# Two-layer trunk: differential attention, retention, pooling mixer and gated convolutional MLP

A Trainium2 kernel in Tile, and a series of changes to it. Each change is traced through the code, then its result is given.

Each of two layers multiplies normalised tokens by w_in, runs attention, retention and pooling on the results, projects them with w_out, and then runs the gated MLP. Weights arrive by DMA into three raw tiles and are split on ScalarE and VectorE into float32r high and low halves, six slots each (the last three w_out units of a layer go to tag "U" instead), so that every product with them is three TensorE matmuls summed in PSUM. PSUM is divided into four "m" banks, two "s", one "b" and one "o", while SBUF tags such as "U", "gain" and "ch3" are reused for different tensors within a layer. Semaphores and slot waits follow from the recorded reads and writes of each tile. Priorities set by at() and the ordering edges of mm() and busy steer the schedule.

## The inputs

The reference program's inputs, by name, type and shape:

~~~text
x: float32 [1, 512, 1024]
norm_mix_pre: float32 [2, 1024]
norm_mix_post: float32 [2, 1024]
w_in: float32 [2, 1024, 2560]
lambda_q1: float32 [2, 64]
lambda_k1: float32 [2, 64]
lambda_q2: float32 [2, 64]
lambda_k2: float32 [2, 64]
diff_subln: float32 [2, 128]
ret_norm: float32 [2, 256]
pool_w: float32 [2, 4, 64, 64]
pool_scale: float32 [2, 256]
w_out: float32 [2, 1024, 1024]
norm_mlp_pre: float32 [2, 1024]
norm_mlp_post: float32 [2, 1024]
w_up: float32 [2, 1024, 5632]
conv_w: float32 [2, 3, 5632]
conv_b: float32 [2, 5632]
w_down: float32 [2, 2816, 1024]
~~~

## The kernel

This version passes the check below.

~~~python
import math
from collections import deque
from contextlib import ExitStack, contextmanager
import numpy as np
import concourse.bass as bass
import concourse.tile as tile
from concourse import mybir
from concourse._compat import with_exitstack
F32 = mybir.dt.float32
F32R = mybir.dt.float32r
I32 = mybir.dt.int32
AF = mybir.ActivationFunctionType
ALU = mybir.AluOpType
AX = mybir.AxisListType
PSUM = bass.MemoryType.PSUM
ORDER = mybir.DependencyInfo(mybir.DependencyClass.NoSync, mybir.DependencyReason.SCHED_ONLY)
P = 128
D = 1024
S = 512
DEPTH = 2
NT = S // P
KC = D // P
DFF = 2816
NFF = DFF // P
NG = NFF // 2
HD = 4
EPS = 1e-6
RSQRT_MAGIC = float(0x5F3759DF - (1 << 31))
NEG = -1.0e30
NW = 6
NRAW = 3
_CONST_PARTS = [
    ("ident", 128), ("mask", 128), ("decay", 512), ("xi", 128), ("zeta", 4), ("bm", 4),
    ("cosa", 32), ("sina", 32), ("cosr", 64), ("sinr", 64), ("cd", 1), ("winv", 2), ("fix", 32),
]
_CONST_AT = {}
_n = 0
for _k, _w in _CONST_PARTS:
    _CONST_AT[_k] = (_n, _n + _w)
    _n += _w
NCONST = _n
_PAR_PARTS = [("conv", 44 * 4), ("gmix", 8), ("gmlp", 8), ("subln", 1), ("retn", 2), ("pools", 2), ("pw", 256)]
_PAR_AT = {}
_n = 0
for _k, _w in _PAR_PARTS:
    _PAR_AT[_k] = (_n, _n + _w)
    _n += _w
NPAR = _n
def _constants():
    c = np.zeros((P, NCONST), np.float32)
    def put(name, a):
        lo, hi = _CONST_AT[name]
        c[:, lo:hi] = np.asarray(a, np.float64).reshape(P, hi - lo).astype(np.float32)
    idx = np.arange(P)
    put("ident", np.eye(P))
    put("mask", np.where(idx[None, :] <= idx[:, None], 0.0, NEG))
    log_g = np.log(1.0 - 2.0 ** (-5.0 - np.arange(4)))
    diff = idx[None, :] - idx[:, None]
    dec = np.where(diff[:, None, :] >= 0, np.exp(np.maximum(diff, 0)[:, None, :] * log_g[None, :, None]), 0.0)
    kscale = 32.0 ** -0.5
    put("decay", dec * kscale)
    hd = idx // 32
    put("xi", np.exp((idx[None, :] + 1.0) * log_g[hd][:, None]))
    put("zeta", np.exp((P - 1.0 - idx[:, None]) * log_g[None, :]) * kscale)
    put("bm", (hd[:, None] == np.arange(4)[None, :]) * 1.0)
    put("cd", np.exp(P * log_g[hd])[:, None])
    pos = np.arange(S, dtype=np.float32)
    for name, rot, theta in (("a", 16, 500000.0), ("r", 32, 10000.0)):
        inv = np.float32(theta) ** (-np.arange(0, rot, 2, dtype=np.float32) / np.float32(rot))
        ang = (pos[:, None] * inv.astype(np.float32)[None, :]).astype(np.float32).astype(np.float64)
        half = rot // 2
        for f, fn in (("cos", np.cos), ("sin", np.sin)):
            t = fn(ang).reshape(NT, P, half).transpose(1, 0, 2)
            put(f + name, t)
    wins = np.array([[2, 4], [8, 16]])
    w_of = wins[:, idx // 64].T
    put("winv", 1.0 / w_of)
    t16 = np.arange(16)
    put("fix", w_of[:, :, None] / np.minimum(t16[None, None, :] + 1, w_of[:, :, None]))
    return c
@with_exitstack
def tile_trunk(ctx: ExitStack, tc: tile.TileContext, x, win, wout, wup, wdown, gpost, par, lam, const, out):
    nc = tc.nc
    te, ve, se, ge, sy = nc.tensor, nc.vector, nc.scalar, nc.gpsimd, nc.sync
    one = ctx.enter_context(tc.tile_pool(name="one", bufs=1))
    wp = ctx.enter_context(tc.tile_pool(name="wp", bufs=NW))
    rp = ctx.enter_context(tc.tile_pool(name="rp", bufs=NRAW))
    t4p = ctx.enter_context(tc.tile_pool(name="t4p", bufs=2))
    t2p = ctx.enter_context(tc.tile_pool(name="t2p", bufs=1))
    sp = ctx.enter_context(tc.tile_pool(name="sp", bufs=12))
    pp = ctx.enter_context(tc.tile_pool(name="pp", bufs=1, space=PSUM))
    uid = [0]
    def nm(s):
        uid[0] += 1
        return f"{s}_{uid[0]}"
    TAGS = {"m": ["m"] * 4, "x": ["s", "s", "b", "o"]}
    BUFS = {"m": 4, "s": 2, "b": 1, "o": 1}
    def bank(tag, shape=(P, 512)):
        return pp.tile(list(shape), F32, tag=tag, name=nm("ps_" + tag), bufs=BUFS[tag])
    ROLES = {"any": list(range(8)), "p0": [0, 1, 2], "p1": [3, 4], "aT": [5, 6], "on": [7]}
    turn = {r: 0 for r in ROLES}
    def t2(role="any", w=512):
        ring = ROLES[role]
        k = ring[turn[role] % len(ring)]
        turn[role] += 1
        return t2p.tile([P, w], F32, tag=f"t2_{k}", name=nm("t2"), padded_shape=[P, 512])
    def t4():
        return t4p.tile([P, D], F32, tag="t4", name=nm("t4"))
    def small(w):
        return sp.tile([P, w], F32, tag="sm", name=nm("sm"), padded_shape=[P, 16])
    def rot_tmp(w):
        return sp.tile([P, w], F32, tag="rt", name=nm("rt"), bufs=2, padded_shape=[P, 256])
    cst = one.tile([P, NCONST], F32, tag="cst", name="cst")
    def C(name):
        lo, hi = _CONST_AT[name]
        return cst[:, lo:hi]
    ident = C("ident")
    xs = one.tile([P, NT, D], F32, tag="xs", name="xs")
    hth = one.tile([P, KC, S], F32R, tag="hth", name="hth")
    htl = one.tile([P, KC, S], F32R, tag="htl", name="htl")
    units = []
    for l in range(DEPTH):
        for s in range(5):
            for j in range(4):
                units.append((win[l, s, j], ("in", l, j)))
        for k in range(KC):
            units.append((wout[l, k], ("out", l, k)))
        for g in range(NG):
            for j in range(4):
                units.append((wup[l, g, j], ("up", l, j)))
        for k in range(NFF):
            units.append((wdown[l, k], ("down", l, k)))
    NU = len(units)
    raws, halves = {}, {}
    state = {"dma": 0, "split": 0, "free": NW, "space": None}
    params = {}
    def load_params(l):
        t = one.tile([P, NPAR], F32, tag="par", name=nm("par"))
        se.dma_start(t, par[l])
        pr = {k: t[:, lo:hi] for k, (lo, hi) in _PAR_AT.items()}
        lam_init = 0.8 - 0.6 * math.exp(-0.3 * l)
        ws = one.tile([P, 8], F32, tag="ws", name=nm("ws"), bufs=2)
        ve.tensor_scalar(ws[:, 0:4], pr["subln"].to_broadcast([P, 4]), 1.0 - lam_init, None, op0=ALU.mult)
        ve.tensor_scalar(ws[:, 4:6], pr["retn"], 0.5, None, op0=ALU.mult)
        ve.tensor_copy(ws[:, 6:8], pr["pools"])
        pr["ws"] = ws
        lr, lp = rot_tmp(256), rot_tmp(128)
        se.dma_start(lr, lam[l:l + 1, :].to_broadcast([P, 256]))
        lv = lr.rearrange("p (a b d) -> p a b d", a=2, b=2)
        ve.tensor_tensor(out=lp.rearrange("p (a d) -> p a d", a=2), in0=lv[:, :, 0, :], in1=lv[:, :, 1, :], op=ALU.mult)
        ls = small(2)
        ve.tensor_reduce(ls, lp.rearrange("p (a d) -> p a d", a=2), axis=AX.X, op=ALU.add)
        le = small(2)
        se.activation(le, ls, AF.Exp)
        nl = one.tile([P, 1], F32, tag="nl", name=nm("nl"), bufs=2)
        ve.tensor_tensor(out=nl, in0=le[:, 1:2], in1=le[:, 0:1], op=ALU.subtract)
        ve.tensor_scalar(nl, nl, -lam_init, None, op0=ALU.add)
        pr["nlam"] = nl
        params[l] = pr
    def emit_dma():
        j = state["dma"]
        if j >= NU:
            return
        state["dma"] += 1
        r = rp.tile([P, D], F32, tag="raw", name=nm("raw"))
        sy.dma_start(r, units[j][0])
        raws[j] = r
    def emit_split():
        j = state["split"]
        if j >= NU:
            return False
        kind, l, i = units[j][1]
        if kind == "out" and i >= KC - 3:
            if state["space"] is None:
                return False
            n = 2 * (i - KC + 3)
            h, lo = state["space"][:, n, :], state["space"][:, n + 1, :]
        else:
            if state["free"] == 0:
                return False
            state["free"] -= 1
            h = wp.tile([P, D], F32R, tag="wh", name=nm("wh"))
            lo = wp.tile([P, D], F32R, tag="wl", name=nm("wl"))
        state["split"] += 1
        r = raws.pop(j)
        if kind == "down":
            se.copy(h, r)
            ve.tensor_tensor(out=lo, in0=r, in1=h.bitcast(F32), op=ALU.subtract)
        else:
            pr = params[l]
            if kind == "out":
                cuts = [(0, D, pr["ws"][:, i:i + 1])]
            else:
                g = pr["gmix" if kind == "in" else "gmlp"]
                cuts = [(c * 512, c * 512 + 512, g[:, 2 * i + c:2 * i + c + 1]) for c in range(2)]
            for a, b, sc in cuts:
                se.activation(h[:, a:b], r[:, a:b], AF.Copy, scale=sc)
                ve.scalar_tensor_tensor(lo[:, a:b], r[:, a:b], sc, h[:, a:b].bitcast(F32), op0=ALU.mult, op1=ALU.subtract)
        halves[j] = (h, lo)
        emit_dma()
        return True
    pending = deque()
    def release(j):
        assert j in halves
        del halves[j]
        kind, l, i = units[j][1]
        if kind != "out" or i < KC - 3:
            pending.append(2)
    def tick():
        for i in range(len(pending)):
            pending[i] -= 1
        while pending and pending[0] <= 0:
            pending.popleft()
            state["free"] += 1
        emit_split()
    STEP = 200
    clock = [10 * STEP]
    @contextmanager
    def at(p):
        old = tc.cur_priority
        tc.cur_priority = int(p)
        yield
        tc.cur_priority = old
    line = []
    def mm(*a, **k):
        r = te.matmul(*a, **k)
        if line:
            tc.add_manual_dep(r.ins, line[-1].ins.name, ORDER, reason="order of main groups")
        line.append(r)
        return r
    def main(fn, u):
        while u not in halves:
            assert emit_split()
        with at(clock[0]):
            fn()
            tick()
        clock[0] += STEP
    def rsqrt(ss, n, inv_n):
        w = small(4 * n)
        v, hv, y, t = (w[:, i * n:(i + 1) * n] for i in range(4))
        ve.tensor_scalar(v, ss, inv_n, EPS, op0=ALU.mult, op1=ALU.add)
        ve.tensor_scalar(hv, ss, 0.5 * inv_n, 0.5 * EPS, op0=ALU.mult, op1=ALU.add)
        ve.tensor_scalar(y.bitcast(I32), v.bitcast(I32), -0.5, RSQRT_MAGIC, op0=ALU.mult, op1=ALU.add)
        for _ in range(3):
            if n == 1:
                ve.tensor_scalar(t, y, y, hv, op0=ALU.mult, op1=ALU.mult)
                ve.tensor_scalar(y, t, 1.5, y, op0=ALU.subtract, op1=ALU.mult)
            else:
                ve.tensor_tensor(out=t, in0=y, in1=y, op=ALU.mult)
                ve.tensor_tensor(out=t, in0=t, in1=hv, op=ALU.mult)
                ve.scalar_tensor_tensor(y, t, 1.5, y, op0=ALU.subtract, op1=ALU.mult)
        return y
    def norm_token(t):
        ss = small(1)
        h = t4()
        se.activation(h, xs[:, t, :], AF.Square, accum_out=ss)
        r = rsqrt(ss, 1, 1.0 / D)
        se.activation(h, xs[:, t, :], AF.Copy, scale=r)
        return h
    def transpose_token(t, h, tags):
        for half in range(2):
            b = bank(tags[half])
            for c in range(4):
                kc = half * 4 + c
                te.transpose(b[:, c * P:(c + 1) * P], h[:, kc * P:(kc + 1) * P], ident)
            bv = b.rearrange("p (c q) -> p c q", c=4)
            dh = hth[:, half * 4:half * 4 + 4, t * P:(t + 1) * P]
            se.copy(dh, bv)
            ve.tensor_tensor(out=htl[:, half * 4:half * 4 + 4, t * P:(t + 1) * P], in0=bv, in1=dh.bitcast(F32), op=ALU.subtract)
    def finish_token(t, ys, gp):
        ss = small(2)
        yg = [t2(), t2()]
        for h in range(2):
            scr = t2()
            se.activation(scr, ys[h], AF.Square, accum_out=ss[:, h:h + 1])
        for h in range(2):
            ve.tensor_tensor(out=yg[h], in0=ys[h], in1=gp[:, h * 512:(h + 1) * 512], op=ALU.mult)
        s1 = small(1)
        ve.tensor_tensor(out=s1, in0=ss[:, 0:1], in1=ss[:, 1:2], op=ALU.add)
        r = rsqrt(s1, 1, 1.0 / D)
        for h in range(2):
            xh = xs[:, t, h * 512:(h + 1) * 512]
            ve.scalar_tensor_tensor(xh, yg[h], r, xh, op0=ALU.mult, op1=ALU.add)
    def load_gain(row):
        g = one.tile([P, D], F32, tag="gain", name=nm("gain"))
        se.dma_start(g, gpost[row:row + 1, :].to_broadcast([P, D]))
        return g
    def mm3(ps, lh, ll, rh, rl, start, stop):
        mm(ps, lhsT=lh, rhs=rh, start=start, stop=False)
        mm(ps, lhsT=lh, rhs=rl, start=False, stop=False)
        mm(ps, lhsT=ll, rhs=rh, start=False, stop=stop)
    def item_tok(ps, j, t, u):
        wh, wl = halves[u]
        for c in range(2):
            kc = 2 * j + c
            sl = slice(t * P, (t + 1) * P)
            mm3(ps, hth[:, kc, sl], htl[:, kc, sl], wh[:, c * 512:(c + 1) * 512], wl[:, c * 512:(c + 1) * 512],
                start=(kc == 0), stop=(kc == KC - 1))
    def item_feat(ps, j, ft, u, a=0, b=S):
        wh, wl = halves[u]
        for c in range(2):
            kc = 2 * j + c
            sl = slice(c * 512 + ft * P, c * 512 + (ft + 1) * P)
            mm3(ps[:, a:b], wh[:, sl], wl[:, sl], hth[:, kc, a:b], htl[:, kc, a:b], start=(kc == 0), stop=(kc == KC - 1))
    CHUNKS = {0: (1, range(0, 4)), 1: (2, range(4, 6)), 2: (3, range(6, 7)), 3: (4, range(7, 8))}
    def chunk_tiles(which):
        res = {}
        for w in which:
            tg, ks = CHUNKS[w]
            th = one.tile([P, len(ks), S], F32R, tag=f"ch{tg}", name=nm("ch"))
            tl = one.tile([P, len(ks), S], F32R, tag=f"cl{tg}", name=nm("cl"))
            for c, k in enumerate(ks):
                res[k] = (th, tl, c)
        return res
    def load_x(t):
        se.dma_start(xs[:, t, :], x[t * P:(t + 1) * P, :])
    se.dma_start(cst[:, 0:P], const[:, 0:P])
    load_x(0)
    load_x(1)
    emit_dma()
    se.dma_start(cst[:, P:], const[:, P:])
    load_params(0)
    emit_dma()
    emit_dma()
    load_x(2)
    load_x(3)
    for t in range(2):
        transpose_token(t, norm_token(t), (("s", "s"), ("b", "o"))[t])
    emit_split()
    emit_split()
    for t in (2, 3):
        transpose_token(t, norm_token(t), (("s", "s"), ("b", "o"))[t - 2])
    for _ in range(NW - 2):
        emit_split()
    unit = [0]
    q_order = (0, 1, 2, 3)
    for l in range(DEPTH):
        pr = params[l]
        u0 = unit[0]
        U = one.tile([P, 12 * 512], F32, tag="U", name=nm("U"))
        qT = U[:, 0:2048].rearrange("p (h s) -> p h s", h=4)
        kT = U[:, 2048:4096].rearrange("p (h s) -> p h s", h=4)
        vv = U[:, 4096:6144].rearrange("p (t f) -> p t f", t=4)
        vr = one.tile([P, NT, 256], F32, tag="U4", name=nm("vr"))
        sg = one.tile([P, 2, S], F32, tag="gain", name=nm("sg"))
        rtok = [one.tile([P, 2, 256], F32, tag=f"ch{3 + f}", name=nm("rtok")) for f in range(2)]
        pooled = [one.tile([P, S], F32, tag=f"cl{3 + f}", name=nm("pooled")) for f in range(2)]
        mixc = chunk_tiles([0, 1])
        def rope(src, groups, width, half, cos, sin):
            v = src.rearrange("p (g d) -> p g d", d=width)
            rot = v[:, :, 0:2 * half].rearrange("p g (s e) -> p g s e", s=2)
            n = groups * 2 * half
            shp = [P, groups, 2, half]
            ct, st = rot_tmp(n), rot_tmp(n)
            cv = ct.rearrange("p (g s e) -> p g s e", g=groups, s=2)
            sv = st.rearrange("p (g s e) -> p g s e", g=groups, s=2)
            cb = cos.unsqueeze(1).unsqueeze(1).to_broadcast(shp)
            sb = sin.unsqueeze(1).unsqueeze(1).to_broadcast(shp)
            ve.tensor_tensor(out=cv, in0=rot, in1=cb, op=ALU.mult)
            ve.tensor_tensor(out=sv, in0=rot, in1=sb, op=ALU.mult)
            ve.tensor_tensor(out=v[:, :, 0:half], in0=cv[:, :, 0, :], in1=sv[:, :, 1, :], op=ALU.subtract)
            ve.tensor_tensor(out=v[:, :, half:2 * half], in0=cv[:, :, 1, :], in1=sv[:, :, 0, :], op=ALU.add)
        cosa = C("cosa").rearrange("p (t e) -> p t e", t=NT)
        sina = C("sina").rearrange("p (t e) -> p t e", t=NT)
        cosr = C("cosr").rearrange("p (t e) -> p t e", t=NT)
        sinr = C("sinr").rearrange("p (t e) -> p t e", t=NT)
        def qk_done(ps, t, dst, scale):
            tok = t4()[:, 0:512]
            se.copy(tok, ps)
            rope(tok, 8, 64, 8, cosa[:, t, :], sina[:, t, :])
            with at(task_p - STEP):
                b = bank("b")
                for h in range(4):
                    te.transpose(b[:, h * P:(h + 1) * P], tok[:, h * P:(h + 1) * P], ident)
                se.activation(dst[:, :, t * P:(t + 1) * P], b.rearrange("p (h q) -> p h q", h=4), AF.Copy, scale=scale)
        def v_done(ps, t):
            se.copy(vv[:, t, :], ps)
        def r_done(ps, t):
            tok = rtok[t // 2][:, t % 2, :]
            se.copy(tok, ps[:, 0:256])
            se.copy(vr[:, t, :], ps[:, 256:512])
            rope(tok, 8, 32, 16, cosr[:, t, :], sinr[:, t, :])
        def gu_done(ps, ft):
            if ft < 2:
                se.activation(sg[:, ft, :], ps, AF.Tanh, scale=0.5)
                ve.scalar_tensor_tensor(sg[:, ft, :], sg[:, ft, :], 1.0, ps, op0=ALU.add, op1=ALU.mult)
            else:
                se.copy(pooled[ft - 2], ps)
        pa, aT_of, o_of = {}, {}, {}
        busy = []
        def unit_a(h, i):
            n = (i + 1) * P
            nm2 = small(2)
            sm2 = small(2)
            ptiles = []
            for m in range(2):
                sb = bank("s")
                te.matmul(sb[:, 0:n], lhsT=qT[64 * m:64 * m + 64, h, i * P:(i + 1) * P],
                          rhs=kT[64 * m:64 * m + 64, h, 0:n], start=True, stop=True)
                ve.tensor_tensor(out=sb[:, n - P:n], in0=sb[:, n - P:n], in1=C("mask"), op=ALU.add)
                ve.tensor_reduce(nm2[:, m:m + 1], sb[:, 0:n], axis=AX.X, op=ALU.max, negate=True)
                p = t2(f"p{m}")
                se.activation(p[:, 0:n], sb[:, 0:n], AF.Exp, bias=nm2[:, m:m + 1], accum_out=sm2[:, m:m + 1])
                ptiles.append(p)
            rc = small(2)
            ve.reciprocal(rc, sm2)
            c2 = small(1)
            ve.tensor_tensor(out=c2, in0=rc[:, 1:2], in1=pr["nlam"], op=ALU.mult)
            se.activation(ptiles[1][:, 0:n], ptiles[1][:, 0:n], AF.Copy, scale=c2)
            ve.scalar_tensor_tensor(ptiles[0][:, 0:n], ptiles[0][:, 0:n], rc[:, 0:1], ptiles[1][:, 0:n], op0=ALU.mult, op1=ALU.add)
            pa[h, i] = ptiles[0]
        def unit_b(h, i):
            n = (i + 1) * P
            a = pa.pop((h, i))
            b = bank("b")
            for k in range(i + 1):
                te.transpose(b[:, k * P:(k + 1) * P], a[:, k * P:(k + 1) * P], ident)
            aT = t2("aT")
            se.copy(aT[:, 0:n], b[:, 0:n])
            aT_of[h, i] = aT
        def unit_c(h, i):
            aT = aT_of.pop((h, i))
            if h == 0:
                o_of[i] = bank("o")
            o = o_of[i]
            for k in range(i + 1):
                te.matmul(o[:, h * P:(h + 1) * P], lhsT=aT[:, k * P:(k + 1) * P], rhs=vv[:, k, h * P:(h + 1) * P],
                          start=(k == 0), stop=(k == i))
            if h == 3:
                sq = t2("p1")
                se.activation(sq, o, AF.Square)
                ss = small(4)
                ve.tensor_reduce(ss, sq.rearrange("p (h d) -> p h d", h=4), axis=AX.X, op=ALU.add)
                r = rsqrt(ss, 4, 1.0 / P)
                on = t2("on")
                ve.tensor_tensor(out=on.rearrange("p (h d) -> p h d", h=4), in0=o.rearrange("p (h d) -> p h d", h=4),
                                 in1=r.unsqueeze(2).to_broadcast([P, 4, P]), op=ALU.mult)
                o_of[i] = on
        def to_mix(b, kc0, n, i):
            bv = b[:, 0:n * P].rearrange("p (c q) -> p c q", c=n)
            th, tl, _ = mixc[kc0]
            dh = th[:, 0:n, i * P:(i + 1) * P]
            se.copy(dh, bv)
            ve.tensor_tensor(out=tl[:, 0:n, i * P:(i + 1) * P], in0=bv, in1=dh.bitcast(F32), op=ALU.subtract)
        def unit_e(i):
            on = o_of.pop(i)
            b = bank("b")
            for h in range(4):
                r = te.transpose(b[:, h * P:(h + 1) * P], on[:, h * P:(h + 1) * P], ident)
            busy.append(r)
            to_mix(b, 0, 4, i)
        ret = {}
        st_bd = [None]
        on_of = {}
        def ret_1(c):
            tok = rtok[c // 2][:, c % 2, :]
            b = bank("b")
            te.transpose(b[:, 0:P], tok[:, 0:P], ident)
            te.transpose(b[:, P:2 * P], tok[:, P:2 * P], ident)
            w = t4()
            qe, kq, kz = w[:, 0:512], w[:, 512:768], w[:, 768:896]
            ge.memset(qe, 0.0)
            zeta = C("zeta").unsqueeze(2).to_broadcast([P, 4, 32])
            ve.tensor_tensor(out=kz.rearrange("p (h d) -> p h d", h=4), in0=tok[:, 128:256].rearrange("p (h d) -> p h d", h=4), in1=zeta, op=ALU.mult)
            for h in range(4):
                sl = slice(32 * h, 32 * h + 32)
                se.copy(qe[sl, h * P:(h + 1) * P], b[sl, 0:P])
            ve.tensor_copy(kq[:, 0:P], b[:, P:2 * P])
            ve.tensor_tensor(out=kq[:, P:2 * P], in0=b[:, 0:P], in1=C("xi"), op=ALU.mult)
            ret[c] = (qe, kq, kz)
        def ret_2(c):
            qe, kq, kz = ret[c]
            b = bank("b")
            te.matmul(b, lhsT=kq[:, 0:P], rhs=qe, start=True, stop=True)
            ve.tensor_tensor(out=qe, in0=b, in1=C("decay"), op=ALU.mult)
        def ret_3(c):
            ind, kq, kz = ret.pop(c)
            b = bank("b")
            if c > 0:
                te.matmul(b[:, 0:256], lhsT=kq[:, P:2 * P], rhs=st_bd[0], start=True, stop=False, skip_group_check=True)
            for h in range(4):
                te.matmul(b[:, 64 * h:64 * h + 64], lhsT=ind[:, h * P:(h + 1) * P], rhs=vr[:, c, 64 * h:64 * h + 64],
                          start=(c == 0), stop=True, skip_group_check=True)
            if c < NT - 1:
                bu = bank("s")
                te.matmul(bu[:, 0:256], lhsT=kz, rhs=vr[:, c, :], start=True, stop=True)
                ns = one.tile([P, 256], F32, tag="state", name=nm("state"), bufs=2)
                bm = C("bm").unsqueeze(2).to_broadcast([P, 4, 64])
                ve.tensor_tensor(out=ns.rearrange("p (h d) -> p h d", h=4), in0=bu[:, 0:256].rearrange("p (h d) -> p h d", h=4), in1=bm, op=ALU.mult)
                if c > 0:
                    ve.scalar_tensor_tensor(ns, st_bd[0], C("cd"), ns, op0=ALU.mult, op1=ALU.add)
                st_bd[0] = ns
            ob = b[:, 0:256].rearrange("p (h d) -> p h d", h=4)
            mu = small(4)
            ve.tensor_reduce(mu, ob, axis=AX.X, op=ALU.add)
            ve.tensor_scalar(mu, mu, 1.0 / 64, None, op0=ALU.mult)
            oc = kq
            ov = oc.rearrange("p (h d) -> p h d", h=4)
            ve.tensor_tensor(out=ov, in0=ob, in1=mu.unsqueeze(2).to_broadcast([P, 4, 64]), op=ALU.subtract)
            sq = t2("p1", 256)
            se.activation(sq, oc, AF.Square)
            ss = small(4)
            ve.tensor_reduce(ss, sq.rearrange("p (h d) -> p h d", h=4), axis=AX.X, op=ALU.add)
            r = rsqrt(ss, 4, 1.0 / 64)
            ve.tensor_tensor(out=ov, in0=ov, in1=r.unsqueeze(2).to_broadcast([P, 4, 64]), op=ALU.mult)
            on_of[c] = oc
        def ret_4(c):
            oc = on_of.pop(c)
            b = bank("b")
            for f in range(2):
                r = te.transpose(b[:, f * P:(f + 1) * P], oc[:, f * P:(f + 1) * P], ident)
            busy.append(r)
            tmp = t2("p1", 256)
            tv = tmp.rearrange("p (f q) -> p f q", f=2)
            sl = slice(c * P, (c + 1) * P)
            ve.tensor_tensor(out=tv, in0=b[:, 0:256].rearrange("p (f q) -> p f q", f=2), in1=sg[:, :, sl], op=ALU.mult)
            th, tl, _ = mixc[4]
            dh = th[:, :, sl]
            se.copy(dh, tv)
            ve.tensor_tensor(out=tl[:, :, sl], in0=tv, in1=dh.bitcast(F32), op=ALU.subtract)
        def pool_f(f):
            u = pooled[f]
            a, b2 = t2("p0"), t2("p0")
            def window(dst, src, lag, sl=slice(0, P)):
                ve.tensor_copy(dst[sl, 0:lag], src[sl, 0:lag])
                ve.tensor_tensor(out=dst[sl, lag:S], in0=src[sl, lag:S], in1=src[sl, 0:S - lag], op=ALU.add)
            window(a, u, 1)
            if f == 1:
                window(b2, a, 2)
                window(a, b2, 4)
            window(b2, a, 8 if f else 2, slice(64, 128))
            fx = C("fix").rearrange("p (f e) -> p f e", f=2)
            for sl, w in ((slice(0, 64), a), (slice(64, 128), b2)):
                ve.tensor_tensor(out=w[sl, 0:16], in0=w[sl, 0:16], in1=fx[sl, f, :], op=ALU.mult)
                ve.scalar_tensor_tensor(u[sl, :], w[sl, :], C("winv")[sl, f:f + 1], u[sl, :], op0=ALU.mult, op1=ALU.subtract)
        def pool_mm(f):
            b = bank("b")
            r = te.matmul(b, lhsT=pr["pw"][:, f * P:(f + 1) * P], rhs=pooled[f], start=True, stop=True)
            busy.append(r)
            mixc.update(chunk_tiles([2 + f]))
            dh, dl, _ = mixc[6 + f]
            se.copy(dh[:, 0, :], b)
            ve.tensor_tensor(out=dl[:, 0, :], in0=b, in1=dh[:, 0, :].bitcast(F32), op=ALU.subtract)
        def attention():
            for i in range(NT):
                for h in range(4):
                    unit_a(h, i)
                    unit_b(h, i)
                    unit_c(h, i)
                unit_e(i)
        def retention(c):
            ret_1(c)
            ret_2(c)
            ret_3(c)
        def gated():
            for c in range(NT):
                ret_4(c)
                if c + 2 < NT:
                    retention(c + 2)
        def pooling():
            for f in range(2):
                pool_f(f)
            for f in range(2):
                pool_mm(f)
        dones = [lambda ps, t: qk_done(ps, t, qT, 0.125), lambda ps, t: qk_done(ps, t, kT, 1.0), v_done, r_done, gu_done]
        banks = {}
        def in_item(s, j, t, rel):
            if (s, t) not in banks:
                banks[s, t] = bank("m")
            u = u0 + 4 * s + j
            (item_feat if s == 4 else item_tok)(banks[s, t], j, t, u)
            if rel:
                release(u)
            if j == 3:
                dones[s](banks.pop((s, t)), t)
        task_p = clock[0] + 16 * STEP
        for s in range(5):
            od = q_order if s == 0 else range(NT)
            for pair in (od[0:2], od[2:4]):
                for j in range(4):
                    for t in pair:
                        main(lambda: in_item(s, j, t, t == od[3]), u0 + 4 * s + j)
                if s == 4:
                    with at(task_p + (8 + 2 * pair[0]) * STEP):
                        (pooling if pair[0] else gated)()
            if s == 2:
                with at(task_p):
                    attention()
                state["space"] = one.tile([P, 6, D], F32R, tag="U", name=nm("U_w"))
            if s == 3:
                with at(task_p + 6 * STEP):
                    retention(0)
                    retention(1)
        unit[0] += 20
        def project(kn, lhs, plan, tags, u0, gain, last=False, hook=None, after={}):
            ys = {}
            gp = None
            def item(k, t, rel):
                if t not in ys:
                    ys[t] = [bank(tg) for tg in tags[t]]
                lh, ll = lhs(k, t)
                wh, wl = halves[u0 + k]
                r = None
                for a, w, first in ((lh, wh, True), (lh, wl, False), (ll, wh, False)):
                    for h in range(2):
                        m = mm(ys[t][h], lhsT=a, rhs=w[:, h * 512:(h + 1) * 512],
                                  start=(k == 0 and first), stop=(k == kn - 1 and w is wh and a is ll))
                        r = r or m
                if k == 0:
                    for x in after.get(t, ()):
                        tc.add_manual_dep(r.ins, x.ins.name, ORDER, reason="banks")
                if rel:
                    release(u0 + k)
            for n, (k, t) in enumerate(plan):
                if hook is not None:
                    hook(k)
                if k == kn - 1 and gp is None:
                    gp = gain()
                main(lambda: item(k, t, all(kk != k for kk, _ in plan[n + 1:])), u0 + k)
                if k < kn - 1:
                    continue
                with at(clock[0] - STEP):
                    finish_token(t, ys[t], gp)
                    if last:
                        sy.dma_start(out[t * P:(t + 1) * P, :], xs[:, t, :])
                    else:
                        transpose_token(t, norm_token(t), tags[t])
        def mix_lhs(k, t):
            a, b, c = mixc[k]
            return a[:, c, t * P:(t + 1) * P], b[:, c, t * P:(t + 1) * P]
        plan = [(k, t) for k in range(KC) for t in (0, 1)] + [(k, t) for k in range(4) for t in (2, 3)]
        plan += [(k, t) for t in (2, 3) for k in range(4, KC)]
        project(KC, mix_lhs, plan, {0: ("m", "m"), 1: ("m", "m"), 2: ("s", "s"), 3: ("b", "o")},
                unit[0], lambda: load_gain(2 * l), after={2: busy, 3: busy})
        state["space"] = None
        unit[0] += KC
        gain2 = load_gain(2 * l + 1)
        conv = pr["conv"].rearrange("p (f c) -> p f c", c=4)
        U2 = one.tile([P, 12, S], F32, tag="U", name=nm("U2"))
        U3 = one.tile([P, 2, S], F32, tag="U4", name=nm("U3"))
        def act32(k):
            return U2[:, k - KC, :] if k < KC + 12 else U3[:, k - KC - 12, :]
        slots = chunk_tiles(range(4))
        gates = {}
        def conv_f(ps, f):
            acc = t2()
            se.activation(acc, ps, AF.Identity, bias=conv[:, f, 3:4], scale=conv[:, f, 2:3])
            ve.scalar_tensor_tensor(acc[:, 1:S], ps[:, 0:S - 1], conv[:, f, 1:2], acc[:, 1:S], op0=ALU.mult, op1=ALU.add)
            ve.scalar_tensor_tensor(acc[:, 2:S], ps[:, 0:S - 2], conv[:, f, 0:1], acc[:, 2:S], op0=ALU.mult, op1=ALU.add)
            return acc
        def up_done(ps, g, ft):
            if ft < 2:
                acc = conv_f(ps, 2 * g + ft)
                se.activation(acc, acc, AF.Gelu_apprx_tanh)
                gates[2 * g + ft] = acc
            else:
                k = 2 * g + ft - 2
                acc = conv_f(ps, NFF + k)
                gt = gates.pop(k)
                if k < KC:
                    ve.tensor_tensor(out=acc, in0=acc, in1=gt, op=ALU.mult)
                    ah, al, c = slots[k]
                    se.copy(ah[:, c, :], acc)
                    ve.tensor_tensor(out=al[:, c, :], in0=acc, in1=ah[:, c, :].bitcast(F32), op=ALU.subtract)
                else:
                    ve.tensor_tensor(out=act32(k), in0=acc, in1=gt, op=ALU.mult)
        u0 = unit[0]
        for g in range(NG):
            tags = ["m"] * 4 if g % 2 == 0 else ["s", "s", "b", "o"]
            bks = {}
            def up_item(j, ft, a, b, rel, done_):
                if ft not in bks:
                    bks[ft] = bank(tags[ft])
                item_feat(bks[ft], j, ft, u0 + 4 * g + j, a, b)
                if rel:
                    release(u0 + 4 * g + j)
                if done_:
                    up_done(bks[ft], g, ft)
            for a, b in ((0, 256), (256, 512)) if g == 0 else ((0, S),):
                for j in range(4):
                    for ft in range(4):
                        main(lambda: up_item(j, ft, a, b, b == S and ft == 3, b == S and j == 3), u0 + 4 * g + j)
        unit[0] += 4 * NG
        if l + 1 < DEPTH:
            load_params(l + 1)
        split_at = set()
        def prep_act(k):
            if k in slots or k >= NFF:
                return
            dst = (hth, htl, k - KC) if k < 2 * KC else slots[k - 2 * KC]
            src = act32(k)
            se.copy(dst[0][:, dst[2], :], src)
            ve.tensor_tensor(out=dst[1][:, dst[2], :], in0=src, in1=dst[0][:, dst[2], :].bitcast(F32), op=ALU.subtract)
            slots[k] = dst
        def hook(k):
            if k >= 2 and k not in split_at:
                split_at.add(k)
                prep_act(KC + 2 * (k - 2))
                prep_act(KC + 2 * (k - 2) + 1)
        def act_lhs(k, t):
            a, b, c = slots[k]
            return a[:, c, t * P:(t + 1) * P], b[:, c, t * P:(t + 1) * P]
        q_order = (2, 3, 0, 1)
        plan = [(k, t) for pair in ((0, 1), (2, 3)) for k in range(2) for t in pair]
        plan += [(k, t) for k in range(2, NFF - 4) for t in range(NT)]
        plan += [(k, t) for t in q_order for k in range(NFF - 4, NFF)]
        project(NFF, act_lhs, plan, {0: ("s", "s"), 1: ("b", "o"), 2: ("m", "m"), 3: ("m", "m")},
                unit[0], lambda: gain2, l == DEPTH - 1, hook)
        unit[0] += NFF
def kernel(**inputs):
    import numpy as _np
    import concourse.bacc as _bacc
    import concourse.tile as _tile
    from concourse import mybir as _mybir
    from concourse.bass_utils import run_bass_kernel_spmd as _run
    a = {k: _np.asarray(v) for k, v in inputs.items()}
    L = DEPTH
    cols = lambda v: v.reshape(L, -1, P).transpose(0, 2, 1)
    conv = _np.concatenate([a["conv_w"], a["conv_b"][:, None, :]], axis=1)
    conv = conv.reshape(L, 4, 2 * NFF, P).transpose(0, 3, 2, 1).reshape(L, P, 8 * NFF)
    pw = _np.zeros((L, P, 256), _np.float32)
    for g in range(4):
        r, f = g % 2, g // 2
        pw[:, 64 * r:64 * r + 64, 128 * f + 64 * r:128 * f + 64 * r + 64] = a["pool_w"][:, g]
    lam = _np.concatenate([a["lambda_q1"], a["lambda_k1"], a["lambda_q2"], a["lambda_k2"]], axis=-1)
    par = _np.concatenate([
        conv, cols(a["norm_mix_pre"]), cols(a["norm_mlp_pre"]), a["diff_subln"][:, :, None],
        cols(a["ret_norm"]), cols(a["pool_scale"]), pw], axis=-1)
    win = a["w_in"].reshape(L, 4, 2, P, 5, 512).transpose(0, 4, 1, 3, 2, 5).reshape(L, 5, 4, P, D)
    wup = a["w_up"].reshape(L, 4, 2, P, 2, NG, 256).transpose(0, 5, 1, 3, 2, 4, 6).reshape(L, NG, 4, P, D)
    gpost = _np.stack([a["norm_mix_post"], a["norm_mlp_post"]], axis=1).reshape(2 * L, D)
    feed = {
        "x": a["x"].reshape(S, D), "win": win, "wout": a["w_out"].reshape(L, KC, P, D), "wup": wup,
        "wdown": a["w_down"].reshape(L, NFF, P, D), "gpost": gpost, "par": par, "lam": lam, "cst": _constants(),
    }
    nc = _bacc.Bacc("TRN2", target_bir_lowering=False, num_devices=1)
    arrays, args = {}, []
    for name, v in feed.items():
        v = _np.ascontiguousarray(v)
        arrays[f"in_{name}"] = v
        args.append(nc.dram_tensor(f"in_{name}", v.shape, _mybir.dt.from_np(v.dtype), kind="ExternalInput").ap())
    args.append(nc.dram_tensor("out_0", (S, D), _mybir.dt.float32, kind="ExternalOutput").ap())
    with _tile.TileContext(nc) as tc:
        tile_trunk(tc, *args)
    r = _run(nc, [arrays], core_ids=[0])
    return r.results[0]["out_0"].reshape(1, S, D)
~~~

## The check

Each version is built for the chip and then run in the instruction-level simulator with its race detector on. The run must end, and the outputs must be finite and agree with the reference within bounds. A version can fail by a data race (a PSUM bank conflict among them), a semaphore race, a deadlock, NaN or inf, wrong values, a read of memory that it has not written, or a refusal by the build. The simulator fills memory that was never written with NaN and refuses most reads of bytes that still belong to an earlier tile. Tile gives a tile its slot at its first write; tiles of one tag take their slots in the order in which the code first writes them, while other ready work may be reordered; a deadlock over slots is found when the kernel is built.

## Change 1, to the kernel above

~~~diff
--- before.py
+++ after.py
@@ -382,8 +382,9 @@
             rope(tok, 8, 32, 16, cosr[:, t, :], sinr[:, t, :])
         def gu_done(ps, ft):
             if ft < 2:
-                se.activation(sg[:, ft, :], ps, AF.Tanh, scale=0.5)
-                ve.scalar_tensor_tensor(sg[:, ft, :], sg[:, ft, :], 1.0, ps, op0=ALU.add, op1=ALU.mult)
+                th = t2("p1")
+                se.activation(th, ps, AF.Tanh, scale=0.5)
+                ve.scalar_tensor_tensor(sg[:, ft, :], th, 1.0, ps, op0=ALU.add, op1=ALU.mult)
             else:
                 se.copy(pooled[ft - 2], ps)
         pa, aT_of, o_of = {}, {}, {}
~~~

The change writes the Tanh result of gu_done into a scratch tile from t2("p1") and leaves only the scalar_tensor_tensor product to be written to sg. Two things are to be checked: whether every earlier holder of the p1 slots, in attention and retention, can release them without waiting on gu_done, and whether sg still gets its slot in tag "gain" and is fully written before ret_4 reads it.

ROLES gives "p1" two slots, t2_3 and t2_4. In code order a layer's requests ahead of `th = t2("p1")` are 16 from unit_a and 4 from unit_c, all in attention(), and 2 `sq` tiles from retention(0) and retention(1). Each is last read inside the unit that writes it: the softmax tile by unit_a's scalar_tensor_tensor, `sq` by its tensor_reduce. None of these units reads sg. The kq tiles of chunks 0 and 1 stay in t4 slots, which th does not use. The six later "p1" requests come from gated(), behind both th tiles. The layer's "any" requests, which also reach t2_3 and t2_4, come from finish_token and conv_f behind those, and layer 0's need nothing of layer 1. So th waits only on work that finishes without it.

sg is one [P, 2, S] tile in tag "gain", bufs=1. Layer 0's sg is the first tile of the tag, and layer 1's comes right after layer 0's gain2, last read by finish_token. Its successor, load_gain(2 * l), is requested in project, behind gated(). The product is now sg's first write. ft 0 and ft 1 each write all 512 columns of sg[:, ft, :] in the first pair of s == 4, and gated() follows that pair, so each ret_4 reads `sg[:, :, sl]` after complete writes.

Verdict: it passes the check.

Result: the version passed the check.

## Change 2, to the kernel above

~~~diff
--- before.py
+++ after.py
@@ -25,7 +25,8 @@
 NG = NFF // 2
 HD = 4
 EPS = 1e-6
-RSQRT_MAGIC = float(0x5F3759DF - (1 << 31))
+RSQRT_MAGIC = float(0x5F3759DF - (1 << 23) - (1 << 31))
+ROOT = 2.0 ** -14
 NEG = -1.0e30
 NW = 6
 NRAW = 3
@@ -39,7 +40,7 @@
     _CONST_AT[_k] = (_n, _n + _w)
     _n += _w
 NCONST = _n
-_PAR_PARTS = [("conv", 44 * 4), ("gmix", 8), ("gmlp", 8), ("subln", 1), ("retn", 2), ("pools", 2), ("pw", 256)]
+_PAR_PARTS = [("gmix", 8), ("gmlp", 8), ("subln", 1), ("retn", 2), ("pools", 2), ("conv", 44 * 4), ("pw", 256)]
 _PAR_AT = {}
 _n = 0
 for _k, _w in _PAR_PARTS:
~~~

The change lowers RSQRT_MAGIC by 1 << 23, adds a constant ROOT, and moves "conv" behind "pools" in _PAR_PARTS. Two things are to be checked: whether the three Newton steps in rsqrt converge to the needed accuracy from the new seed, and whether the column ranges in _PAR_AT match the order in which kernel() concatenates par.

rsqrt builds its seed by integer arithmetic on the bits of v, so taking 1 << 23 off RSQRT_MAGIC lowers the seed's exponent by one and halves it. At v = 1 its magnitude goes from 0.966 to 0.483. The negative sign still turns three times and ends positive. With r(1.5 - 0.5r²) the three passes give 0.668, 0.853 and 0.969, so this norm comes out about 3 percent short. That is one fault, but it only shrinks what rsqrt returns.

kernel() still concatenates par as conv, norm_mix_pre, norm_mlp_pre, diff_subln, ret_norm, pool_scale, pw. Conv therefore lies in columns 0 to 175 and norm_mix_pre in 176 to 183. The new _PAR_AT reads gmix from 0 to 7, gmlp from 8 to 15 and conv from 21 to 196. NPAR stays 453, so the DMA still fits and nothing is refused. emit_split then scales w_in rows by convolution taps and biases of feature tiles 0 and 1, conv_f reads taps shifted by 21 columns, and its last 21 columns are norm gains and scales. This second fault replaces whole factors, signs included, and dominates the output.

Verdict: it gives wrong values.

Result: the version gave wrong values.

~~~text
output 0 (1, 512, 1024): relative error 1.259e+00 (under 2e-2 is asked for); farthest at (0, 395, 631): 4.041864395141602 for -8.834660530090332
~~~

## Change 3, to the kernel above

This one passes the check and is taken as given; a later change starts from it.

~~~diff
--- before.py
+++ after.py
@@ -286,9 +286,9 @@
         se.dma_start(g, gpost[row:row + 1, :].to_broadcast([P, D]))
         return g
     def mm3(ps, lh, ll, rh, rl, start, stop):
-        mm(ps, lhsT=lh, rhs=rh, start=start, stop=False)
-        mm(ps, lhsT=lh, rhs=rl, start=False, stop=False)
-        mm(ps, lhsT=ll, rhs=rh, start=False, stop=stop)
+        te.matmul(ps, lhsT=lh, rhs=rh, start=start, stop=False)
+        te.matmul(ps, lhsT=lh, rhs=rl, start=False, stop=False)
+        te.matmul(ps, lhsT=ll, rhs=rh, start=False, stop=stop)
     def item_tok(ps, j, t, u):
         wh, wl = halves[u]
         for c in range(2):
~~~

## Change 4, on top of change 3

~~~diff
--- before.py
+++ after.py
@@ -221,13 +221,6 @@
         tc.cur_priority = int(p)
         yield
         tc.cur_priority = old
-    line = []
-    def mm(*a, **k):
-        r = te.matmul(*a, **k)
-        if line:
-            tc.add_manual_dep(r.ins, line[-1].ins.name, ORDER, reason="order of main groups")
-        line.append(r)
-        return r
     def main(fn, u):
         while u not in halves:
             assert emit_split()
@@ -382,8 +375,9 @@
             rope(tok, 8, 32, 16, cosr[:, t, :], sinr[:, t, :])
         def gu_done(ps, ft):
             if ft < 2:
-                se.activation(sg[:, ft, :], ps, AF.Tanh, scale=0.5)
-                ve.scalar_tensor_tensor(sg[:, ft, :], sg[:, ft, :], 1.0, ps, op0=ALU.add, op1=ALU.mult)
+                th = t2("p1")
+                se.activation(th, ps, AF.Tanh, scale=0.5)
+                ve.scalar_tensor_tensor(sg[:, ft, :], th, 1.0, ps, op0=ALU.add, op1=ALU.mult)
             else:
                 se.copy(pooled[ft - 2], ps)
         pa, aT_of, o_of = {}, {}, {}
@@ -548,15 +542,14 @@
                     unit_b(h, i)
                     unit_c(h, i)
                 unit_e(i)
-        def retention(c):
-            ret_1(c)
-            ret_2(c)
-            ret_3(c)
+        def retention():
+            for c in range(NT):
+                ret_1(c)
+                ret_2(c)
+                ret_3(c)
         def gated():
             for c in range(NT):
                 ret_4(c)
-                if c + 2 < NT:
-                    retention(c + 2)
         def pooling():
             for f in range(2):
                 pool_f(f)
@@ -589,8 +582,7 @@
                 state["space"] = one.tile([P, 6, D], F32R, tag="U", name=nm("U_w"))
             if s == 3:
                 with at(task_p + 6 * STEP):
-                    retention(0)
-                    retention(1)
+                    retention()
         unit[0] += 20
         def project(kn, lhs, plan, tags, u0, gain, last=False, hook=None, after={}):
             ys = {}
@@ -603,7 +595,7 @@
                 r = None
                 for a, w, first in ((lh, wh, True), (lh, wl, False), (ll, wh, False)):
                     for h in range(2):
-                        m = mm(ys[t][h], lhsT=a, rhs=w[:, h * 512:(h + 1) * 512],
+                        m = te.matmul(ys[t][h], lhsT=a, rhs=w[:, h * 512:(h + 1) * 512],
                                   start=(k == 0 and first), stop=(k == kn - 1 and w is wh and a is ll))
                         r = r or m
                 if k == 0:
~~~

The change removes mm and its chain, puts gu_done's Tanh into a t2("p1") tile, and emits all four retention chunks before gated. Two things are to be checked: whether project's matmuls, without the chain, still accumulate each bank of ys from its start=True matmul onward, and whether the two t4 slots and bank "b" suffice while on_of keeps each chunk's kq until ret_4.

project creates ys[t] in its k = 0 item and passes start=True only to that item's first matmul per bank. plan lists k ascending for every t, 24 matmuls per bank at KC = 8. All write one PSUM tile, so each follows the previous as a write after a write, and the Trainium skill, "TensorE: Matmul & The Clock Gate", states that MATMULs start and complete in program order. The sums do not need the chain.

Tag t4 has two slots. ret_1 takes `w = t4()`, ret_3 sets `oc = kq`, and only ret_4 pops on_of, so chunks 0 and 1 hold both. ret_1(2) transposes into "b", bufs=1, and `ge.memset(qe, 0.0)` needs a third slot. Every reader of that bank writes qe or kq, so "b" stays held. ret_4(0), which would free a slot, needs its own "b" tile, behind ret_1(2) in code order. The circle is closed.

The two th tiles wait behind the `sq` tiles of chunks 2 and 3 in "p1", so gu_done keeps two "m" banks. project's t = 0 takes the other two and t = 1 gets none.

Verdict: it deadlocks.

Result: the version deadlocked.

~~~text
DeadlockException: Deadlock detected!
Tile par_726_4128 (needed by I-4129, InstDMACopy from kernel.py::139) is waiting for a slot of tag 'par' of pool 'one' (bufs=1); all of that tag's slots are held by par_2_86.
Tile t4_367_1600 (needed by I-1601, InstMemset from kernel.py::456) is waiting for a slot of tag 't4' of pool 't4p' (bufs=2); all of that tag's slots are held by t4_347_1506, t4_357_1552.
Tile ps_m_424_1900 (needed by I-1902, InstMatmult from kernel.py::598) is waiting for a slot of tag 'm' of pool 'pp' (bufs=4); all of that tag's slots are held by ps_m_384_1688, ps_m_388_1701, ps_m_421_1888, ps_m_422_1889.
[cut]
~~~

## Change 5, to the kernel above

~~~diff
--- before.py
+++ after.py
@@ -603,7 +603,7 @@
                 r = None
                 for a, w, first in ((lh, wh, True), (lh, wl, False), (ll, wh, False)):
                     for h in range(2):
-                        m = mm(ys[t][h], lhsT=a, rhs=w[:, h * 512:(h + 1) * 512],
+                        m = te.matmul(ys[t][h], lhsT=a, rhs=w[:, h * 512:(h + 1) * 512],
                                   start=(k == 0 and first), stop=(k == kn - 1 and w is wh and a is ll))
                         r = r or m
                 if k == 0:
~~~

The change makes project call te.matmul directly, so its matmuls leave the chain in line, which now links only the matmuls of mm3. Two things are to be checked: whether the slots of wh, wl and the PSUM banks are released in an order that lets both project and the chained mm3 groups proceed, and whether each bank of ys[t] accumulates completely, from its start=True matmul, before finish_token reads it.

`line` is now appended only by mm3, so each of its ORDER edges leads to an mm3 matmul earlier in the code, and `after` leads to the ten earlier entries of busy. The six wh and wl slots are taken in unit order, and a slot's last reader stands in the code ahead of the split that reuses it. The mixing project takes four "m" banks behind those of s == 4, and "s", "s", "b", "o" behind every request of attention, retention and pooling. The down project takes "s", "s", "b", "o" behind g = 9 and "m" behind g = 10. No holder waits on a later taker.

Each ys[t][h] is one [P, 512] F32 bank of 2 KiB, written by 24 matmuls at KC = 8 or 66 at NFF = 22. plan lists k ascending per t, so start=True comes first, and the rest follow as writes to the same tile. The Trainium skill, "PSUM — Partial Sum Buffer", limits the clearing by another group's first matmul to that group's own bank. finish_token is emitted after the k == kn - 1 item and reads ys[h], so it depends on every one of these writes.

Verdict: it passes the check.

Result: the version passed the check.
